# Interleaving two float32 tensors element by element along the last axis

A Trainium2 kernel in Tile, and a series of changes to it. Each change is traced through the code, then its result is given.

The kernel cuts each flat input into `n` = 8 blocks of 128 partitions by 8192 columns and builds each output block in two halves, each woven into one of the buffers `ot[0]` and `ot[1]`. Sync loads `xt[b]` and `yt[b]` with `b = k % 2`, vector writes x into the even columns and y into the odd columns of `ot[h]`, and scalar stores `ot[h]`. Each of the four vector copies of a block adds 1 to `woven`; sync waits on that count before it reloads an input buffer, and scalar waits on it before it stores. Vector waits on `xsem`, `hsem` and `ysem` for the loads, and on `osem[h]` for the preceding store from the `ot[h]` it rewrites. At the end scalar clears a contiguous run of semaphores, and sync waits on `osem[1]` and sets it back.

## The reference

~~~python
import numpy as np
def setup_inputs():
    batch, seq, dim = 32, 256, 1024
    return {
        "x": np.random.randn(batch, seq, dim).astype(np.float32),
        "y": np.random.randn(batch, seq, dim).astype(np.float32),
    }
def reference(x: np.ndarray, y: np.ndarray) -> np.ndarray:
    batch, seq, dim = x.shape
    result = np.zeros((batch, seq, dim * 2), dtype=np.float32)
    result[..., 0::2] = x
    result[..., 1::2] = y
    return result.astype(np.float32)
import numpy as _np_drawn
_drawn = setup_inputs
def setup_inputs():
    _np_drawn.random.seed(255864058)
    return _drawn()
~~~

## The kernel

This version passes the check below.

~~~python
import concourse.bass as bass
import concourse.tile as tile
from concourse import mybir
def _interleave(nc, x, y, out):
    P = 128
    W = 8192
    H = W // 2
    total = 1
    for s in x.shape:
        total *= s
    n = total // (P * W)
    assert n * P * W == total
    def rows(ap, names, k):
        flat = ap.rearrange("b s d -> (b s d)")
        return flat[k * names : (k + 1) * names].rearrange("(p w) -> p w", p=P)
    fp32 = mybir.dt.float32
    xt = [nc.alloc_sbuf_tensor(f"xt{b}", [P, W], fp32).ap() for b in (0, 1)]
    yt = [nc.alloc_sbuf_tensor(f"yt{b}", [P, W], fp32).ap() for b in (0, 1)]
    ot = [nc.alloc_sbuf_tensor(f"ot{b}", [P, W], fp32).ap() for b in (0, 1)]
    xsem = [nc.alloc_semaphore(f"xsem{b}") for b in (0, 1)]
    hsem = nc.alloc_semaphore("hsem")
    ysem = [nc.alloc_semaphore(f"ysem{b}") for b in (0, 1)]
    woven = nc.alloc_semaphore("woven")
    osem = [nc.alloc_semaphore(f"osem{b}") for b in (0, 1)]
    xs = [rows(x, P * W, k) for k in range(n)]
    ys = [rows(y, P * W, k) for k in range(n)]
    os_ = [rows(out, 2 * P * W, k) for k in range(n)]
    nc.sync.dma_start(out=xt[0][:, :H], in_=xs[0][:, :H]).then_inc(xsem[0], 16)
    nc.sync.dma_start(out=xt[0][:, H:], in_=xs[0][:, H:]).then_inc(hsem, 16)
    for k in range(n):
        b = k % 2
        if k >= 2:
            nc.sync.wait_ge(woven, 4 * (k - 2) + 3)
        if k:
            nc.sync.dma_start(out=xt[b], in_=xs[k]).then_inc(xsem[b], 16)
        if k >= 2:
            nc.sync.wait_ge(woven, 4 * (k - 2) + 4)
        nc.sync.dma_start(out=yt[b], in_=ys[k]).then_inc(ysem[b], 16)
    for k in range(n):
        b = k % 2
        for h in (0, 1):
            c = slice(h * H, (h + 1) * H)
            if h == 0:
                nc.vector.wait_ge(xsem[b], 16 * (k // 2 + 1))
            elif k == 0:
                nc.vector.wait_ge(hsem, 16)
            if k:
                nc.vector.wait_ge(osem[h], 16 * k)
            nc.vector.tensor_copy(out=ot[h][:, 0::2], in_=xt[b][:, c]).then_inc(woven, 1)
            if h == 0:
                nc.vector.wait_ge(ysem[b], 16 * (k // 2 + 1))
            nc.vector.tensor_copy(out=ot[h][:, 1::2], in_=yt[b][:, c]).then_inc(woven, 1)
    for k in range(n):
        for h in (0, 1):
            nc.scalar.wait_ge(woven, 4 * k + 2 * h + 2)
            nc.scalar.dma_start(
                out=os_[k][:, h * W : (h + 1) * W], in_=ot[h]
            ).then_inc(osem[h], 16)
    nc.scalar.wait_ge(osem[0], 16 * n)
    used = sorted(s.num for s in [*xsem, hsem, *ysem, woven, osem[0]])
    assert used == list(range(used[0], used[-1] + 1)), used
    nc.scalar.sem_clear(range(used[0], used[-1] + 1))
    nc.sync.nop(nofuse=True).wait_op(osem[1], 16 * n, "sem-ge").then_inc(
        osem[1], -16 * n
    )
def kernel_body(tc, x, y, out):
    nc = tc.nc
    tc.close()
    tc.compile()
    _interleave(nc, x, y, out)
    blocks = nc.main_func.blocks
    for engine in (mybir.EngineType.SP, mybir.EngineType.SP):
        opening = blocks[0].instructions
        at, moved = next(
            (b, i)
            for b in blocks[1:]
            for i in b.instructions
            if i.engine == engine and i.opcode == "DMACopy"
        )
        assert not (moved.sync_info and moved.sync_info.on_wait)
        body = at.instructions
        body.remove(moved)
        gate = next(
            n
            for n, i in enumerate(opening)
            if i.engine == engine and i.opcode == "Drain"
        )
        opening.insert(gate, moved)
        at.instructions = body
        blocks[0].instructions = opening
_INS = ['x', 'y']
_OUTS = [((32, 256, 2048), 'float32')]
def kernel(**inputs):
    import numpy as _np
    import concourse.bacc as _bacc
    import concourse.tile as _tile
    from concourse import mybir as _mybir
    from concourse.bass_utils import run_bass_kernel_spmd as _run
    nc = _bacc.Bacc("TRN2", target_bir_lowering=False, num_devices=1)
    arrays, args = {}, []
    for name in _INS:
        a = _np.ascontiguousarray(inputs[name])
        if a.dtype.kind in "iu":
            a = a.astype(_np.int64)
        arrays[f"in_{name}_dram"] = a
        args.append(nc.dram_tensor(f"in_{name}_dram", a.shape, _mybir.dt.from_np(a.dtype), kind="ExternalInput").ap())
    for i, (shape, dtype) in enumerate(_OUTS):
        dt = _mybir.dt.from_np(_np.dtype(dtype))
        args.append(nc.dram_tensor(f"out_{i}_dram", shape, dt, kind="ExternalOutput").ap())
    with _tile.TileContext(nc) as tc:
        kernel_body(tc, *args)
    r = _run(nc, [arrays], core_ids=[0])
    got = tuple(r.results[0][f"out_{i}_dram"] for i in range(len(_OUTS)))
    return got[0]
~~~

## The check

Each version is built for the chip and then run in the instruction-level simulator with its race detector on. The run must end, and the outputs must be finite and agree with the reference within bounds. A version can fail by a data race (a PSUM bank conflict among them), a semaphore race, a deadlock, NaN or inf, wrong values, a read of memory that it has not written, or a refusal by the build. The simulator fills memory that was never written with NaN and refuses most reads of bytes that still belong to an earlier tile. Tile gives a tile its slot at its first write; tiles of one tag take their slots in the order in which the code first writes them, while other ready work may be reordered; a deadlock over slots is found when the kernel is built.

## Change 1, to the kernel above

~~~diff
--- before.py
+++ after.py
@@ -19,9 +19,12 @@
     ot = [nc.alloc_sbuf_tensor(f"ot{b}", [P, W], fp32).ap() for b in (0, 1)]
     xsem = [nc.alloc_semaphore(f"xsem{b}") for b in (0, 1)]
     hsem = nc.alloc_semaphore("hsem")
+    qsem = nc.alloc_semaphore("qsem")
     ysem = [nc.alloc_semaphore(f"ysem{b}") for b in (0, 1)]
     woven = nc.alloc_semaphore("woven")
     osem = [nc.alloc_semaphore(f"osem{b}") for b in (0, 1)]
+    cuts = [0, W // 4, W]
+    parts = [slice(a, b) for a, b in zip(cuts, cuts[1:])]
     xs = [rows(x, P * W, k) for k in range(n)]
     ys = [rows(y, P * W, k) for k in range(n)]
     os_ = [rows(out, 2 * P * W, k) for k in range(n)]
@@ -46,6 +49,8 @@
                 nc.vector.wait_ge(hsem, 16)
             if k:
                 nc.vector.wait_ge(osem[h], 16 * k)
+            if (k, h) == (1, 0):
+                nc.vector.wait_ge(qsem, 16)
             nc.vector.tensor_copy(out=ot[h][:, 0::2], in_=xt[b][:, c]).then_inc(woven, 1)
             if h == 0:
                 nc.vector.wait_ge(ysem[b], 16 * (k // 2 + 1))
@@ -53,11 +58,19 @@
     for k in range(n):
         for h in (0, 1):
             nc.scalar.wait_ge(woven, 4 * k + 2 * h + 2)
+            if (k, h) == (0, 0):
+                for c in parts[:-1]:
+                    nc.scalar.dma_start(
+                        out=os_[k][:, c], in_=ot[h][:, c]
+                    ).then_inc(qsem, 16)
+                c = parts[-1]
+                nc.scalar.dma_start(out=os_[k][:, c], in_=ot[h][:, c]).then_inc(osem[h], 16)
+                continue
             nc.scalar.dma_start(
                 out=os_[k][:, h * W : (h + 1) * W], in_=ot[h]
             ).then_inc(osem[h], 16)
     nc.scalar.wait_ge(osem[0], 16 * n)
-    used = sorted(s.num for s in [*xsem, hsem, *ysem, woven, osem[0]])
+    used = sorted(s.num for s in [*xsem, hsem, qsem, *ysem, woven, osem[0]])
     assert used == list(range(used[0], used[-1] + 1)), used
     nc.scalar.sem_clear(range(used[0], used[-1] + 1))
     nc.sync.nop(nofuse=True).wait_op(osem[1], 16 * n, "sem-ge").then_inc(
~~~

The first store, from `ot[0]`, is split into a quarter signalled on a new semaphore `qsem` and a remainder signalled on `osem[0]`, with a matching vector wait and a wider clear list. Two things are to be checked: whether both pieces of that store have landed before the vector engine rewrites `ot[0]`, and whether `qsem` lies within the contiguous cleared range and is finished with before `sem_clear`.

For `(k, h) == (0, 0)` scalar sends columns 0 to 2047 of `ot[0]` with `.then_inc(qsem, 16)` and columns 2048 to 8191 with `.then_inc(osem[h], 16)`. The next writer of `ot[0]` is the x copy of block 1, half 0. Ahead of it stand `nc.vector.wait_ge(osem[h], 16 * k)`, with threshold 16, and `nc.vector.wait_ge(qsem, 16)`. The Trainium skill's page "DMA: Bandwidth & Descriptors" gives no completion order between transfers of one queue, and says the full 16 means all data landed. Each piece has its own full count, so both have landed before the rewrite. `osem[0]` still gains 16 per block, so later thresholds stay exact.

`qsem` is allocated between `hsem` and `ysem`, and the new list names it there, so eight successive allocations are listed and the contiguity assertion holds. Its only wait precedes vector's fifth copy. Scalar reaches `sem_clear` after waiting for `woven` at 4 * 7 + 2 + 2 = 32, which needs that copy. `qsem` is therefore finished with, and its quarter is already in the output.

Verdict: it passes the check.

Result: the version passed the check.

## Change 2, to the kernel above

~~~diff
--- before.py
+++ after.py
@@ -34,7 +34,7 @@
         if k:
             nc.sync.dma_start(out=xt[b], in_=xs[k]).then_inc(xsem[b], 16)
         if k >= 2:
-            nc.sync.wait_ge(woven, 4 * (k - 2) + 4)
+            nc.sync.wait_ge(woven, 2 * (k - 2) + 2)
         nc.sync.dma_start(out=yt[b], in_=ys[k]).then_inc(ysem[b], 16)
     for k in range(n):
         b = k % 2
~~~

The `woven` threshold that sync awaits before reloading `yt[b]` changes from `4 * (k - 2) + 4` to `2 * (k - 2) + 2`. Two things are to be checked: whether the waits on sync ahead of the `yt[b]` load cover both halves' reads of `yt[b]` in block `k - 2`, and whether the `ysem[b]` wait on vector still ensures that block `k`'s data is in place for both halves' copies.

In block `k - 2` the four vector copies bring `woven` to 4(k - 2) + 1 through 4(k - 2) + 4. The second and the fourth read `yt[b]`: columns 0 to 4095, then 4096 to 8191. For `k = 2` sync first waits for `woven` at 3 ahead of the `xt[0]` load. The next wait, `2 * (k - 2) + 2`, asks for 2 and is already met. The load of all 8192 columns of `yt[0]` is therefore ordered after three copies only.

The fourth copy, block 0's y copy for `h == 1`, still reads `yt[0]` when that load is free to write it. Nothing on sync ahead of that load waits for this copy to end, so the load and the read of columns 4096 to 8191 are unordered.

The `ysem[b]` wait asks for `16 * (k // 2 + 1)`, and each load adds 16, so it does show that block `k`'s load has landed. It does not hold block 2's load back until the fourth copy has ended, so block 0's second half can be woven from block 2's y: a data race on `yt[0]`.

Verdict: it fails with a data race.

Result: the version failed with a data race.

~~~text
RaceCondition: Single-core race (core 0)
WRITE(yt0) without proper synchronization with prior op READ(yt0) which is DVE instruction #4, but this WRITE is only synchronized with DVE instructions through #3. The current op is SDMA packets on HWDGE queue of SP (qSPDynamicHW) engines 0,1,2,3,4,5,6,7,8,9,10,11,12,13,14,15 (#6 on engine 0).
Prior Instruction I-118 : DVE TensorCopy out=[dt.float32@ot1_set+1:[[8192, 128], [2, 4096]]] in=[dt.float32@yt0_set+4096:[[8192, 128], [1, 4096]]]  update:S[woven]++1
Current Instruction I-91 :  SP DMACopy wait:S[woven]>=2 out=[dt.float32@yt0_set:[[8192, 128], [1, 8192]]] in=[dt.float32@in_y_dram_set+2097152:[[8192, 128], [1, 8192]]] queue=qSPDynamicHW mode=Copy oob_is_err=True cce_op=AluOpType.bypass single_packet=False ant_dge_precooked=True  update:S[ysem0]+=16
~~~

## Change 3, to the kernel above

~~~diff
--- before.py
+++ after.py
@@ -16,7 +16,7 @@
     fp32 = mybir.dt.float32
     xt = [nc.alloc_sbuf_tensor(f"xt{b}", [P, W], fp32).ap() for b in (0, 1)]
     yt = [nc.alloc_sbuf_tensor(f"yt{b}", [P, W], fp32).ap() for b in (0, 1)]
-    ot = [nc.alloc_sbuf_tensor(f"ot{b}", [P, W], fp32).ap() for b in (0, 1)]
+    ot = nc.alloc_sbuf_tensor("ot", [P, 2 * W], fp32).ap()
     xsem = [nc.alloc_semaphore(f"xsem{b}") for b in (0, 1)]
     hsem = nc.alloc_semaphore("hsem")
     ysem = [nc.alloc_semaphore(f"ysem{b}") for b in (0, 1)]
@@ -30,39 +30,31 @@
     for k in range(n):
         b = k % 2
         if k >= 2:
-            nc.sync.wait_ge(woven, 4 * (k - 2) + 3)
+            nc.sync.wait_ge(woven, 2 * (k - 2) + 1)
         if k:
             nc.sync.dma_start(out=xt[b], in_=xs[k]).then_inc(xsem[b], 16)
         if k >= 2:
-            nc.sync.wait_ge(woven, 4 * (k - 2) + 4)
+            nc.sync.wait_ge(woven, 2 * (k - 2) + 2)
         nc.sync.dma_start(out=yt[b], in_=ys[k]).then_inc(ysem[b], 16)
     for k in range(n):
         b = k % 2
-        for h in (0, 1):
-            c = slice(h * H, (h + 1) * H)
-            if h == 0:
-                nc.vector.wait_ge(xsem[b], 16 * (k // 2 + 1))
-            elif k == 0:
-                nc.vector.wait_ge(hsem, 16)
-            if k:
-                nc.vector.wait_ge(osem[h], 16 * k)
-            nc.vector.tensor_copy(out=ot[h][:, 0::2], in_=xt[b][:, c]).then_inc(woven, 1)
-            if h == 0:
-                nc.vector.wait_ge(ysem[b], 16 * (k // 2 + 1))
-            nc.vector.tensor_copy(out=ot[h][:, 1::2], in_=yt[b][:, c]).then_inc(woven, 1)
+        nc.vector.wait_ge(xsem[b], 16 * (k // 2 + 1))
+        if k == 0:
+            nc.vector.wait_ge(hsem, 16)
+        else:
+            nc.vector.wait_ge(osem[1 - b], 16 * ((k - 1) // 2 + 1))
+        nc.vector.tensor_copy(out=ot[:, 0::2], in_=xt[b]).then_inc(woven, 1)
+        nc.vector.wait_ge(ysem[b], 16 * (k // 2 + 1))
+        nc.vector.tensor_copy(out=ot[:, 1::2], in_=yt[b]).then_inc(woven, 1)
     for k in range(n):
-        for h in (0, 1):
-            nc.scalar.wait_ge(woven, 4 * k + 2 * h + 2)
-            nc.scalar.dma_start(
-                out=os_[k][:, h * W : (h + 1) * W], in_=ot[h]
-            ).then_inc(osem[h], 16)
-    nc.scalar.wait_ge(osem[0], 16 * n)
+        nc.scalar.wait_ge(woven, 2 * k + 2)
+        nc.scalar.dma_start(out=os_[k], in_=ot).then_inc(osem[k % 2], 16)
+    assert n % 2 == 0
+    nc.scalar.wait_ge(osem[0], 8 * n)
     used = sorted(s.num for s in [*xsem, hsem, *ysem, woven, osem[0]])
     assert used == list(range(used[0], used[-1] + 1)), used
     nc.scalar.sem_clear(range(used[0], used[-1] + 1))
-    nc.sync.nop(nofuse=True).wait_op(osem[1], 16 * n, "sem-ge").then_inc(
-        osem[1], -16 * n
-    )
+    nc.sync.nop(nofuse=True).wait_op(osem[1], 8 * n, "sem-ge").then_inc(osem[1], -8 * n)
 def kernel_body(tc, x, y, out):
     nc = tc.nc
     tc.close()
~~~

The two `ot` buffers become one of double width, each block is woven by two full-width copies and stored by one transfer, and stores alternate between the `osem` semaphores. Two things are to be checked: whether the `osem[1 - b]` wait ensures that the preceding store has finished reading `ot` before it is rewritten, and whether the renumbered `woven` waits cover the last reads of `xt[b]` and `yt[b]` before reload.

Block `k` now stores all of `ot`, 16384 columns, in one transfer that adds 16 to `osem[k % 2]`. Before block `k` is woven, vector waits on `osem[1 - b]`, the parity of block `k - 1`, for `16 * ((k - 1) // 2 + 1)`. Exactly (k - 1) // 2 + 1 stores of that parity exist up to block `k - 1`, so the preceding store must have reached its full count. The store of block `k - 2` was awaited in the same way one block earlier. No store is still reading `ot` when its columns are rewritten.

Vector makes two copies per block, x at `woven` 2k + 1 and y at 2k + 2, each reading its whole input buffer. Sync waits for `2 * (k - 2) + 1` before reloading `xt[b]` and for `2 * (k - 2) + 2` before `yt[b]`, the counts of those single reads. Scalar's `2 * k + 2` covers both copies. With `n` = 8 each `osem` receives four stores, 64, which equals the final `8 * n`.

Verdict: it passes the check.

Result: the version passed the check.
